# Buffer rebalancing around the PEER expert phase: deeper activation prefetch, extra PSUM banks for the up projection, pipelined key scoring, and relocated gather scratch and accumulator

A Trainium2 kernel in Tile, reviewed for correctness before it was run.

## The reference

~~~python
import math
import jax, jax.numpy as jnp
from jax import lax
import numpy as np
D_MODEL = 1024
BATCH = 1
SEQ = 512
DEPTH = 1
PLE_DIM = 256
ATTN_WIDTH = D_MODEL // 2
CONV_WIDTH = D_MODEL - ATTN_WIDTH
ATTN_HEAD_DIM = 64
N_ATTN_HEADS = ATTN_WIDTH // (2 * ATTN_HEAD_DIM)
ATTN_V_DIM = 2 * ATTN_HEAD_DIM
QK_COLS = N_ATTN_HEADS * 2 * ATTN_HEAD_DIM
V_COLS = N_ATTN_HEADS * ATTN_V_DIM
IN_COLS = 2 * QK_COLS + V_COLS + 2 * CONV_WIDTH
CONV_KERNEL = 31
ROPE_THETA = 10000.0
Q_BLOCK = 128
N_PEER_HEADS = 8
N_KEYS = 128
N_EXPERTS = N_KEYS * N_KEYS
PEER_TOPK = 16
PEER_QUERY_DIM = 256
PEER_HALF = PEER_QUERY_DIM // 2
PEER_CHUNK = 128
EPS = 1e-6
kernel_name = "hymba_conv_diffattn_peer_ple"
def rms_norm(x, g):
    xf = x.astype(jnp.float32)
    y = xf * lax.rsqrt(jnp.mean(xf * xf, axis=-1, keepdims=True) + EPS)
    return (y * g.astype(jnp.float32)).astype(x.dtype)
def layer_norm(x, g, b):
    xf = x.astype(jnp.float32)
    mu = jnp.mean(xf, axis=-1, keepdims=True)
    var = jnp.mean(jnp.square(xf - mu), axis=-1, keepdims=True)
    y = (xf - mu) * lax.rsqrt(var + EPS)
    return (y * g.astype(jnp.float32) + b.astype(jnp.float32)).astype(x.dtype)
def rope(x, pos):
    d = x.shape[-1]
    half = d // 2
    inv_freq = 1.0 / (ROPE_THETA ** (jnp.arange(half, dtype=jnp.float32) * 2.0 / d))
    ang = pos.astype(jnp.float32)[:, None] * inv_freq[None, :]
    cos, sin = jnp.cos(ang), jnp.sin(ang)
    x1, x2 = x[..., :half], x[..., half:]
    return jnp.concatenate([x1 * cos - x2 * sin, x2 * cos + x1 * sin], axis=-1)
def diff_attention(q, k, v, lam, subln_g, lambda_init):
    B, H, _, S, d = q.shape
    pos = jnp.arange(S)
    qf = rope(q.astype(jnp.float32), pos) * (d ** -0.5)
    kf = rope(k.astype(jnp.float32), pos)
    vf = v.astype(jnp.float32)
    nb = S // Q_BLOCK
    qb = jnp.moveaxis(qf.reshape(B, H, 2, nb, Q_BLOCK, d), 3, 0)
    def block(args):
        qblk, i = args
        s = jnp.einsum('bhcqd,bhckd->bhcqk', qblk, kf)
        qpos = i * Q_BLOCK + jnp.arange(Q_BLOCK)
        mask = pos[None, :] <= qpos[:, None]
        s = jnp.where(mask, s, -jnp.inf)
        pr = jax.nn.softmax(s, axis=-1)
        a = pr[:, :, 0] - lam * pr[:, :, 1]
        return jnp.einsum('bhqk,bhkd->bhqd', a, vf)
    out = lax.map(block, (qb, jnp.arange(nb)))
    out = out.transpose(1, 0, 3, 2, 4).reshape(B, S, H, -1)
    out = rms_norm(out, subln_g) * (1.0 - lambda_init)
    return out.reshape(B, S, -1)
def conv_module(cv, cg, w, b, ln_g, ln_b):
    u = cv * jax.nn.sigmoid(cg)
    y = lax.conv_general_dilated(
        u, w[:, None, :].astype(u.dtype), window_strides=(1,),
        padding=[(CONV_KERNEL - 1, 0)], dimension_numbers=('NWC', 'WIO', 'NWC'),
        feature_group_count=CONV_WIDTH) + b
    return jax.nn.silu(layer_norm(y, ln_g, ln_b))
def peer(m, wq, keys, u_tab, v_tab):
    B, S, D = m.shape
    T = B * S
    mf = m.reshape(T, D)
    q = (mf @ wq).reshape(T, N_PEER_HEADS, 2, PEER_HALF)
    s = jnp.einsum('thcd,cnd->thcn', q.astype(jnp.float32), keys.astype(jnp.float32))
    sv, si = lax.top_k(s, PEER_TOPK)
    cand = sv[:, :, 0, :, None] + sv[:, :, 1, None, :]
    cs, ci = lax.top_k(cand.reshape(T, N_PEER_HEADS, PEER_TOPK * PEER_TOPK), PEER_TOPK)
    e1 = jnp.take_along_axis(si[:, :, 0], ci // PEER_TOPK, axis=-1)
    e2 = jnp.take_along_axis(si[:, :, 1], ci % PEER_TOPK, axis=-1)
    hk = N_PEER_HEADS * PEER_TOPK
    experts = (e1 * N_KEYS + e2).reshape(T, hk)
    gates = jax.nn.softmax(cs, axis=-1).reshape(T, hk)
    nc = T // PEER_CHUNK
    def chunk(args):
        xc, ec, gc = args
        u = u_tab[ec]
        a = jnp.einsum('cd,ckd->ck', xc, u).astype(jnp.float32)
        h = jax.nn.gelu(a, approximate=False) * gc
        vv = v_tab[ec]
        return jnp.einsum('ck,ckd->cd', h.astype(vv.dtype), vv)
    y = lax.map(chunk, (mf.reshape(nc, PEER_CHUNK, D), experts.reshape(nc, PEER_CHUNK, hk),
                        gates.reshape(nc, PEER_CHUNK, hk)))
    return y.reshape(B, S, D).astype(m.dtype)
def setup_inputs(seed: int = 0) -> dict:
    key = jax.random.key(seed)
    ks = jax.random.split(key, 24)
    f32 = jnp.float32
    nrm = lambda k, shape, s: jax.random.normal(k, shape, f32) * s
    gain = lambda k, shape: 1.0 + 0.02 * jax.random.normal(k, shape, f32)
    L, D = DEPTH, D_MODEL
    return {
        "x": nrm(ks[0], (BATCH, SEQ, D), 1.0),
        "p": nrm(ks[1], (DEPTH, BATCH, SEQ, PLE_DIM), 1.0),
        "attn_norm_g": gain(ks[2], (L, D)),
        "w_in": nrm(ks[3], (L, D, IN_COLS), D ** -0.5),
        "lambda_q1": nrm(ks[4], (L, ATTN_HEAD_DIM), 0.1),
        "lambda_k1": nrm(ks[5], (L, ATTN_HEAD_DIM), 0.1),
        "lambda_q2": nrm(ks[6], (L, ATTN_HEAD_DIM), 0.1),
        "lambda_k2": nrm(ks[7], (L, ATTN_HEAD_DIM), 0.1),
        "subln_g": gain(ks[8], (L, ATTN_V_DIM)),
        "conv_w": nrm(ks[9], (L, CONV_KERNEL, CONV_WIDTH), CONV_KERNEL ** -0.5),
        "conv_b": nrm(ks[10], (L, CONV_WIDTH), 0.02),
        "conv_ln_g": gain(ks[11], (L, CONV_WIDTH)),
        "conv_ln_b": nrm(ks[12], (L, CONV_WIDTH), 0.02),
        "w_out": nrm(ks[13], (L, D, D), D ** -0.5),
        "ffn_norm_g": gain(ks[14], (L, D)),
        "peer_wq": nrm(ks[15], (L, D, N_PEER_HEADS * PEER_QUERY_DIM), D ** -0.5),
        "peer_keys": nrm(ks[16], (L, 2, N_KEYS, PEER_HALF), PEER_HALF ** -0.5),
        "peer_u": nrm(ks[17], (L, N_EXPERTS, D), D ** -0.5),
        "peer_v": nrm(ks[18], (L, N_EXPERTS, D), N_PEER_HEADS ** -0.5),
        "ple_norm_g": gain(ks[19], (L, D)),
        "ple_w_gate": nrm(ks[20], (L, D, D), D ** -0.5),
        "ple_w_proj": nrm(ks[21], (L, PLE_DIM, D), PLE_DIM ** -0.5),
        "final_norm_g": gain(ks[22], (D,)),
    }
def reference(x, p, attn_norm_g, w_in, lambda_q1, lambda_k1, lambda_q2, lambda_k2, subln_g,
              conv_w, conv_b, conv_ln_g, conv_ln_b, w_out, ffn_norm_g, peer_wq, peer_keys,
              peer_u, peer_v, ple_norm_g, ple_w_gate, ple_w_proj, final_norm_g):
    B, S, D = x.shape
    H, d, dv = N_ATTN_HEADS, ATTN_HEAD_DIM, ATTN_V_DIM
    h = x
    for l in range(DEPTH):
        a = rms_norm(h, attn_norm_g[l])
        z = a @ w_in[l]
        q = z[..., :QK_COLS].reshape(B, S, H, 2, d).transpose(0, 2, 3, 1, 4)
        k = z[..., QK_COLS:2 * QK_COLS].reshape(B, S, H, 2, d).transpose(0, 2, 3, 1, 4)
        v = z[..., 2 * QK_COLS:2 * QK_COLS + V_COLS].reshape(B, S, H, dv).transpose(0, 2, 1, 3)
        c0 = 2 * QK_COLS + V_COLS
        cv = z[..., c0:c0 + CONV_WIDTH]
        cg = z[..., c0 + CONV_WIDTH:]
        lambda_init = 0.8 - 0.6 * math.exp(-0.3 * l)
        lam = (jnp.exp(jnp.sum(lambda_q1[l].astype(jnp.float32) * lambda_k1[l].astype(jnp.float32)))
               - jnp.exp(jnp.sum(lambda_q2[l].astype(jnp.float32) * lambda_k2[l].astype(jnp.float32)))
               + lambda_init)
        attn_out = diff_attention(q, k, v, lam, subln_g[l], lambda_init).astype(h.dtype)
        conv_out = conv_module(cv, cg, conv_w[l], conv_b[l], conv_ln_g[l], conv_ln_b[l]).astype(h.dtype)
        h = h + jnp.concatenate([attn_out, conv_out], axis=-1) @ w_out[l]
        h = h + peer(rms_norm(h, ffn_norm_g[l]), peer_wq[l], peer_keys[l], peer_u[l], peer_v[l])
        e = p[l] @ ple_w_proj[l]
        gate = jax.nn.sigmoid(rms_norm(h, ple_norm_g[l]) @ ple_w_gate[l])
        h = h + e * gate
    return rms_norm(h, final_norm_g)
_drawn_inputs = setup_inputs
def setup_inputs(seed=0):
    import zlib
    import numpy as np
    out = dict(_drawn_inputs(seed))
    spreads = {}
    factors = {'subln_g': 8.811,
     'conv_ln_g': 10.033,
     'conv_ln_b': 19.228,
     'ffn_norm_g': 7.935,
     'ple_norm_g': 200.0,
     'final_norm_g': 22.378}
    for name, (base, spread) in spreads.items():
        noise = np.random.default_rng([zlib.crc32(name.encode()), seed]).standard_normal(out[name].shape)
        drawn = base * np.exp(spread * noise) if base else spread * noise
        out[name] = __import__('jax').numpy.asarray(drawn.astype(out[name].dtype))
    for name, factor in factors.items():
        out[name] = (out[name] * factor).astype(out[name].dtype)
    return out
~~~

## The kernel before

This version passed the check below.

~~~python
import itertools
from contextlib import ExitStack
import numpy as np
import concourse.bass as bass
import concourse.tile as tile
from concourse import mybir
from concourse._compat import with_exitstack
F32 = mybir.dt.float32
F32R = mybir.dt.float32r
BF16 = mybir.dt.bfloat16
F16 = mybir.dt.float16
U32 = mybir.dt.uint32
I32 = mybir.dt.int32
AF = mybir.ActivationFunctionType
OP = mybir.AluOpType
AX = mybir.AxisListType
PSUM = bass.MemoryType.PSUM
S, D = 512, 1024
NT = S // 128
KT = D // 128
H, HD = 4, 64
TAPS = 31
NH, NK, TOPK = 8, 128, 16
HC = 2 * NH
NA = 3
TA = NA * 128
KEEP = 5
DIRECT = [c for c in range(8, 112) if c % 5 == 3]
GC = 8
GT = 32
NG = TA // GT
GB = 16
HG = 4
WARM = 12
MIX = 2
EMB = 8
FIRST, PER = 16, 3
ROWS = 4
ACT_EVERY = 3
GS = 16384.0
EPS = 1e-6
LAMBDA_INIT = 0.2
NEG = -3.0e38
def f32(ap):
    return ap.bitcast(F32)
@with_exitstack
def hymba_layer(ctx: ExitStack, tc: tile.TileContext, I, out):
    nc = tc.nc
    V, A, P, T = nc.vector, nc.scalar, nc.gpsimd, nc.tensor
    def load(dst, src):
        nc.sync.dma_start(dst, src)
    def split(src, hi, lo):
        A.activation(hi, src, AF.Copy)
        V.tensor_tensor(lo, src, f32(hi), op=OP.subtract)
    def mm3(ps, wh, wl, xh, xl, first, last):
        T.matmul(ps, wh, xh, start=first, stop=False)
        T.matmul(ps, wh, xl, start=False, stop=False)
        T.matmul(ps, wl, xh, start=False, stop=last)
    def rsqrt(pool, v, scale, E=V):
        shape = list(v.shape)
        a, y, w = (pool.tile(shape, F32, name="rsq%d" % i, bufs=2) for i in range(3))
        V.tensor_scalar(a, v, scale, EPS, op0=OP.mult, op1=OP.add)
        V.tensor_scalar(w.bitcast(I32), a.bitcast(I32), 1, None, op0=OP.logical_shift_right)
        V.tensor_scalar(y.bitcast(I32), w.bitcast(I32), -1.0, float(0x5F3759DF), op0=OP.mult, op1=OP.add)
        for _ in range(3):
            if shape[1] == 1:
                E.scalar_tensor_tensor(w, y, a, y, op0=OP.mult, op1=OP.mult)
            else:
                E.tensor_tensor(w, y, y, op=OP.mult)
                E.tensor_tensor(w, w, a, op=OP.mult)
            E.tensor_scalar(w, w, -0.5, 1.5, op0=OP.mult, op1=OP.add)
            E.tensor_tensor(y, y, w, op=OP.mult)
        return y
    const = ctx.enter_context(tc.tile_pool(name="const", bufs=1))
    def cload(name, shape, src, pool=None):
        t = (pool or att).tile(shape, F32, name=name)
        load(t, src)
        return t
    psf = tc.alloc_tile_pool(name="psf", bufs=6, space=PSUM)
    def bank():
        return psf.tile([128, 512], F32, name="bank")
    def bank2():
        return psf.tile([128, 512], F32, name="bank2", bufs=2)
    mid = tc.alloc_tile_pool(name="mid", bufs=1)
    cH = mid.tile([128, KT, S], F32R, name="cH")
    cL = mid.tile([128, KT, S], F32R, name="cL")
    cy = mid.tile([128, 4, S], F32, name="cy")
    att = tc.alloc_tile_pool(name="att", bufs=1, side="right")
    inp = tc.alloc_tile_pool(name="inp", bufs=1)
    ones = const.tile([128, 128], F32, name="ones")
    V.memset(ones, 1.0)
    eps = const.tile([128, 1], F32, name="eps")
    V.memset(eps, EPS)
    A.activation(att.tile([128, 1], F32, name="first"), eps, AF.Identity)
    warm = bank2()
    for _ in range(WARM):
        T.matmul(warm[:, 0:128], ones, ones, start=True, stop=True)
    g1 = cload("g1", [128, KT], I["g1"])
    xTs = []
    raw0, hi0, lo0 = (inp.tile([128, KT, 128], d, name=n, bufs=b) for d, n, b in ((F32, "wraw", 3), (F32R, "whi", 2), (F32R, "wlo", 2)))
    for k in range(KT):
        if k in (0, 2):
            load(raw0[:, 2 * k:2 * k + 4], I["w_in"][16, :, 2 * k:2 * k + 4])
        xT = inp.tile([128, S], F32, name="xT", bufs=3)
        load(xT, I["xT"][:, k])
        xTs.append(xT)
    aH = inp.tile([128, KT, S], F32R, name="aH")
    aL = inp.tile([128, KT, S], F32R, name="aL")
    for k in range(KT):
        if k in (0, 2):
            ks = slice(2 * k, 2 * k + 4)
            split(raw0[:, ks], hi0[:, ks], lo0[:, ks])
        A.activation(aH[:, k], xTs[k], AF.Identity, scale=g1[:, k:k + 1])
        V.scalar_tensor_tensor(aL[:, k], xTs[k], g1[:, k:k + 1], f32(aH[:, k]), op0=OP.mult, op1=OP.subtract)
    def weight(src, shape):
        raw = inp.tile(shape, F32, name="wraw", bufs=3)
        load(raw, src)
        hi = inp.tile(shape, F32R, name="whi", bufs=2)
        lo = inp.tile(shape, F32R, name="wlo", bufs=2)
        split(raw, hi, lo)
        return hi, lo
    def proj(i, w=None):
        hi, lo = w or weight(I["w_in"][i], [128, KT, 128])
        ps = bank()
        for k in range(KT):
            mm3(ps, hi[:, k], lo[:, k], aH[:, k], aL[:, k], k == 0, k == KT - 1)
        return ps
    PADW = TAPS - 1
    u = mid.tile([128, 4, PADW + S], F32, name="u")
    V.memset(u[:, :, 0:PADW], 0.0)
    qz = att.tile([128, H, 2, S], F32, name="qz")
    for h in range(H):
        P.memset(qz[64:128, h, 0], 0.0)
        P.memset(qz[0:64, h, 1], 0.0)
    kr = att.tile([128, H, S], F32, name="kr")
    vn = att.tile([128, NT, S], F32, name="vn")
    pgs = proj(12 + 4, (hi0, lo0))
    ident = cload("ident", [128, 128], I["ident"], const)
    iota = cload("iota", [128, 128], I["iota"].to_broadcast([128, 128]), const)
    convw = cload("convw", [128, 4, TAPS], I["convw"], mid)
    convb = cload("convb", [128, 4], I["convb"], mid)
    r1 = att.tile([128, S], F32, name="r1")
    ss = att.tile([128, NT, 2], F32, name="ss")
    for t in range(NT):
        for n in range(2):
            xt = inp.tile([128, S], F32, name="xT", bufs=3)
            load(xt, I["x"][t * 128:t * 128 + 128, n * S:n * S + S])
            A.activation(xt, xt, AF.Square, accum_out=ss[:, t, n:n + 1])
    rn = att.tile([128, NT], F32, name="rn")
    V.tensor_tensor(rn, ss[:, :, 0], ss[:, :, 1], op=OP.add)
    rn = rsqrt(att, rn, 1.0 / D)
    rp = bank2()
    for t in range(NT):
        rb = inp.tile([128, 128], F32, name="rb", bufs=2)
        A.activation(rb, ones, AF.Copy, scale=rn[:, t:t + 1])
        T.matmul(rp[:, t * 128:t * 128 + 128], rb, ident, start=True, stop=True)
    A.activation(r1, rp, AF.Copy)
    for ct in range(4):
        pg = pgs if ct == 0 else proj(12 + 4 + ct)
        sg = inp.tile([128, S], F32, name="sg", bufs=2)
        V.tensor_tensor(sg, pg, r1, op=OP.mult)
        A.activation(sg, sg, AF.Sigmoid)
        pv = proj(12 + ct)
        cvr = inp.tile([128, S], F32, name="cvr", bufs=2)
        V.tensor_tensor(cvr, pv, r1, op=OP.mult)
        V.tensor_tensor(u[:, ct, PADW:], cvr, sg, op=OP.mult)
    perm = cload("perm", [128, 128], I["perm"])
    cos = cload("cos", [128, S], I["cos"])
    sin = cload("sin", [128, S], I["sin"])
    cmask = cload("cmask", [128, 128], I["cmask"])
    clng = cload("clng", [128, 4], I["clng"], mid)
    clnb = cload("clnb", [128, 4], I["clnb"], mid)
    subg = cload("subg", [128, 1], I["subg"])
    lams = cload("lams", [128, 4, HD], I["lams"].to_broadcast([128, 4, HD]))
    maskb = att.tile([128, 128], BF16, name="maskb")
    identb = att.tile([128, 128], BF16, name="identb")
    A.activation(maskb, cmask, AF.Copy)
    A.activation(identb, ident, AF.Copy)
    V.tensor_tensor(cos, cos, r1, op=OP.mult)
    V.tensor_tensor(sin, sin, r1, op=OP.mult)
    lp = att.tile([128, 2, HD], F32, name="lp")
    lam = att.tile([128, 4], F32, name="lam")
    V.tensor_tensor(lp, lams[:, 0::2], lams[:, 1::2], op=OP.mult)
    V.tensor_reduce(lam[:, 0:2], lp, axis=AX.X, op=OP.add)
    A.activation(lam[:, 0:2], lam[:, 0:2], AF.Exp)
    V.tensor_tensor(lam[:, 2:3], lam[:, 1:2], lam[:, 0:1], op=OP.subtract)
    V.tensor_scalar(lam[:, 3:4], lam[:, 2:3], -LAMBDA_INIT, None, op0=OP.add)
    nlam = lam[:, 3:4]
    V.tensor_scalar(subg, subg, 1.0 - LAMBDA_INIT, None, op0=OP.mult)
    vps = [bank() for _ in range(NT)]
    for k2 in range(KT // 2):
        hi, lo = weight(I["w_v"][k2], [128, 2, S])
        for j in range(2):
            k = 2 * k2 + j
            for t in range(NT):
                sl = slice(t * 128, t * 128 + 128)
                mm3(vps[t], aH[:, k, sl], aL[:, k, sl], hi[:, j], lo[:, j], k == 0, k == KT - 1)
    for t in range(NT):
        A.activation(vn[:, t], vps[t], AF.Identity, scale=rn[:, t:t + 1])
    def qk(h):
        for isk in range(2):
            ps = proj(4 * isk + h)
            raw = inp.tile([128, S], F32, name="qraw", bufs=2)
            A.activation(raw, ps, AF.Copy, scale=1.0 if isk else HD ** -0.5)
            pp = bank2()
            T.matmul(pp, perm, raw, start=True, stop=True)
            rot = inp.tile([128, S], F32, name="rot", bufs=2)
            V.tensor_tensor(rot, pp, sin, op=OP.mult)
            V.tensor_tensor(raw, raw, cos, op=OP.mult)
            if isk:
                V.tensor_tensor(kr[:, h], raw, rot, op=OP.add)
            else:
                for c in range(2):
                    sl = slice(c * HD, c * HD + HD)
                    V.tensor_tensor(qz[sl, h, c], raw[sl], rot[sl], op=OP.add)
    zz = att.tile([128, H, NT, 5], F32, name="zz")
    obank, un = {}, {}
    def att_scores(h, t):
        W = (t + 1) * 128
        pr = []
        for c in range(2):
            ps = bank()
            T.matmul(ps[:, :W], qz[:, h, c, t * 128:W], kr[:, h, :W], start=True, stop=False)
            T.matmul(ps[:, t * 128:W], identb, maskb, start=False, stop=True)
            nm = att.tile([128, 1], F32, name="nm", bufs=8)
            V.tensor_reduce(nm, ps[:, :W], axis=AX.X, op=OP.max, negate=True)
            p = att.tile([128, S], F32, name="p%d" % c, bufs=MIX + 2)
            A.activation(p[:, :W], ps[:, :W], AF.Exp, bias=nm, accum_out=zz[:, h, t, c:c + 1])
            pr.append(p)
        un[h, t] = pr
    def att_mix(h, t):
        W = (t + 1) * 128
        z = zz[:, h, t]
        pr = un[h, t]
        V.reciprocal(z[:, 2:4], z[:, 0:2])
        V.tensor_scalar(z[:, 4:5], z[:, 3:4], z[:, 0:1], nlam, op0=OP.mult, op1=OP.mult)
        V.scalar_tensor_tensor(pr[0][:, :W], pr[1][:, :W], z[:, 4:5], pr[0][:, :W], op0=OP.mult, op1=OP.add)
        tp = bank()
        for kb in range(t + 1):
            T.transpose(tp[:, kb * 128:kb * 128 + 128], pr[0][:, kb * 128:kb * 128 + 128], ident)
        aT = att.tile([128, S], F32, name="aT", bufs=2)
        A.activation(aT[:, :W], tp[:, :W], AF.Copy)
        un[h, t] = aT
    def att_value(h, t):
        if t == 0:
            obank[h] = bank2()
        aT = un.pop((h, t))
        for kb in range(t + 1):
            T.matmul(obank[h][:, t * 128:t * 128 + 128], aT[:, kb * 128:kb * 128 + 128],
                     vn[:, kb, h * 128:h * 128 + 128], start=kb == 0, stop=kb == t)
        if t == NT - 1:
            sub_norm(h)
    ob = {}
    def sub_norm(h):
        osb = att.tile([128, NT, 128], F32, name="osb", bufs=2)
        of = att.tile([128, NT], F32, name="of", bufs=2)
        for t in range(NT):
            A.activation(osb[:, t], obank[h][:, t * 128:t * 128 + 128], AF.Square, scale=zz[:, h, t, 2:3], accum_out=of[:, t:t + 1])
        if h < H - 1:
            of = rsqrt(att, of, 1.0 / 128, P)
        else:
            A.activation(of, of, AF.Sqrt, bias=eps, scale=1.0 / 128)
            V.reciprocal(of, of)
        V.tensor_tensor(of, of, zz[:, h, :, 2], op=OP.mult)
        for t in range(NT):
            A.activation(osb[:, t], obank[h][:, t * 128:t * 128 + 128], AF.Copy, scale=of[:, t:t + 1])
        ob[h] = osb
    def head_out(h):
        tp = bank()
        for t in range(NT):
            T.transpose(tp[:, t * 128:t * 128 + 128], ob[h][:, t], ident)
        A.activation(cH[:, h], tp, AF.Identity, scale=subg)
        V.scalar_tensor_tensor(cL[:, h], tp, subg, f32(cH[:, h]), op0=OP.mult, op1=OP.subtract)
    emb = []
    def embed_load():
        pv, wv = (I[i].rearrange("(k p) n -> p k n", p=128) for i in ("pT", "wp"))
        for src in (pv, wv[:, :, 0:512], wv[:, :, 512:]):
            emb.append(inp.tile([128, KT, 128], F32, name="wraw", bufs=3).rearrange("p (k a) c -> p k (a c)", k=2))
            load(emb[-1], src)
    ed = tc.dram_tile([NT, 128, D], F32, name="e_spill")
    def embed(t, n):
        ps = bank()
        for k in range(2):
            T.matmul(ps, emb[0][:, k, t * 128:t * 128 + 128], emb[1 + n][:, k], start=k == 0, stop=k == 1)
        es = inp.tile([128, S], F32, name="cvr", bufs=2)
        A.activation(es, ps, AF.Copy)
        load(ed[t, :, n * 512:n * 512 + 512], es)
    units = [(h, t) for h in range(H) for t in range(NT)]
    qk(0)
    qk(1)
    for i in range(len(units) + MIX + 1):
        if i < len(units):
            h, t = units[i]
            att_scores(h, t)
            if t == NT - 1 and h + 2 < H:
                qk(h + 2)
        if 0 <= i - MIX < len(units):
            att_mix(*units[i - MIX])
        if 0 <= i - MIX - 1:
            h, t = units[i - MIX - 1]
            att_value(h, t)
            if t == 2 and h > 0:
                head_out(h - 1)
        if i == EMB:
            embed_load()
        if 0 <= i - EMB - 1 < 2 * NT:
            embed(*divmod(i - EMB - 1, 2))
    head_out(H - 1)
    inp.release()
    att.release()
    wop = tc.alloc_tile_pool(name="wop", bufs=1, reuse_waits="tile")
    woH, woL = [], []
    for k in range(KT):
        raw = wop.tile([128, D], F32, name="woraw", bufs=2)
        load(raw, I["w_out"][k * 128:(k + 1) * 128])
        woH.append(wop.tile([128, D], F32R, name="woH%d" % k))
        woL.append(wop.tile([128, D], F32R, name="woL%d" % k))
        split(raw, woH[k], woL[k])
    for ct in range(4):
        A.activation(cy[:, ct], u[:, ct, 0:S], AF.Identity, scale=convw[:, ct, 0:1], bias=convb[:, ct:ct + 1])
        for j in range(1, TAPS):
            V.scalar_tensor_tensor(cy[:, ct], u[:, ct, j:j + S], convw[:, ct, j:j + 1], cy[:, ct], op0=OP.mult, op1=OP.add)
    mean = bank2()
    for ct in range(4):
        T.matmul(mean, ones, cy[:, ct], start=ct == 0, stop=ct == 3)
    mu = wop.tile([128, S], F32, name="mu")
    A.activation(mu, mean, AF.Copy, scale=1.0 / 512)
    var = bank2()
    for ct in range(4):
        V.tensor_tensor(cy[:, ct], cy[:, ct], mu, op=OP.subtract)
        sq = wop.tile([128, S], F32, name="csq", bufs=2)
        A.activation(sq, cy[:, ct], AF.Square)
        T.matmul(var, ones, sq, start=ct == 0, stop=ct == 3)
    A.activation(mu, var, AF.Sqrt, bias=eps, scale=1.0 / 512)
    V.reciprocal(mu, mu)
    for ct in range(4):
        V.tensor_tensor(cy[:, ct], cy[:, ct], mu, op=OP.mult)
        A.activation(cy[:, ct], cy[:, ct], AF.Silu, scale=clng[:, ct:ct + 1], bias=clnb[:, ct:ct + 1])
        split(cy[:, ct], cH[:, H + ct], cL[:, H + ct])
    hd = tc.dram_tile([NT, 128, D], F32, name="h1_spill")
    ad = tc.dram_tile([NK - KEEP - len(DIRECT), 128, TA], F32, name="a_spill")
    gd = tc.dram_tile([NG, 128, NK, GT], F32, name="g_spill")
    mB = const.tile([128, D], F32, name="mB")
    bidx = const.tile([128, NH * TOPK], U32, name="bidx")
    bgate = const.tile([128, NH * TOPK], F32, name="bgate")
    mhl = tc.alloc_tile_pool(name="mhl", bufs=1, side="right", reuse_waits="tile")
    mTH = mhl.tile([128, KT, S], F32R, name="mTH")
    mTL = mhl.tile([128, KT, S], F32R, name="mTL")
    op = tc.alloc_tile_pool(name="op", bufs=2, reuse_waits="tile")
    fg = op.tile([128, D], F32, name="fg", bufs=1)
    load(fg, I["fg"].to_broadcast([128, D]))
    pss = {}
    def outp(t, n, k0, k1):
        if k0 == 0:
            pss[t, n] = bank()
        sl = slice(t * 128, t * 128 + 128)
        ns = slice(n * 512, n * 512 + 512)
        for k in range(k0, k1):
            mm3(pss[t, n], cH[:, k, sl], cL[:, k, sl], woH[k][:, ns], woL[k][:, ns], k == 0, k == KT - 1)
    ms = {}
    def norm2(t):
        sl = slice(t * 128, t * 128 + 128)
        xt = op.tile([128, D], F32, name="xt")
        load(xt, I["x"][sl])
        h1 = op.tile([128, D], F32, name="h1")
        for n in range(2):
            ns = slice(n * 512, n * 512 + 512)
            V.tensor_tensor(h1[:, ns], pss[t, n], xt[:, ns], op=OP.add)
        load(hd[t], h1)
        rs = op.tile([128, 2], F32, name="rs")
        for n in range(2):
            ns = slice(n * 512, n * 512 + 512)
            A.activation(xt[:, ns], h1[:, ns], AF.Square, accum_out=rs[:, n:n + 1])
        V.tensor_tensor(rs[:, 0:1], rs[:, 0:1], rs[:, 1:2], op=OP.add)
        inv = rsqrt(op, rs[:, 0:1], 1.0 / D)
        ms[t] = mB if t == NA else op.tile([128, D], F32, name="m")
        for n in range(2):
            ns = slice(n * 512, n * 512 + 512)
            V.scalar_tensor_tensor(ms[t][:, ns], h1[:, ns], inv, fg[:, ns], op0=OP.mult, op1=OP.mult)
    def turn(t):
        sl = slice(t * 128, t * 128 + 128)
        for g in range(2):
            tp = bank2()
            for j in range(4):
                k = 4 * g + j
                T.transpose(tp[:, j * 128:j * 128 + 128], ms[t][:, k * 128:k * 128 + 128], ident)
            tv = tp.rearrange("p (k t) -> p k t", k=4)
            ks = slice(4 * g, 4 * g + 4)
            A.activation(mTH[:, ks, sl], tv, AF.Copy)
            V.tensor_tensor(mTL[:, ks, sl], tv, f32(mTH[:, ks, sl]), op=OP.subtract)
    for k0, k1 in ((0, H - 1), (H - 1, H)):
        for t in range(NA):
            for n in range(2):
                outp(t, n, k0, k1)
    for t in range(NA):
        for n in range(2):
            outp(t, n, H, KT)
        norm2(t)
    for n in range(2):
        outp(NA, n, 0, KT)
    norm2(NA)
    for t in range(NA):
        turn(t)
    turn(NA)
    op.release()
    wop.release()
    mid.release()
    psf.release()
    psu = ctx.enter_context(tc.tile_pool(name="psu", bufs=2, space=PSUM, reuse_waits="tile"))
    psr = tc.alloc_tile_pool(name="psr", bufs=6, space=PSUM, reuse_waits="tile")
    def rbank():
        return psr.tile([128, 512], F32, name="rbank")
    gap = tc.alloc_tile_pool(name="gap", bufs=KEEP, reuse_waits="tile")
    gp = tc.alloc_tile_pool(name="gp", bufs=1, reuse_waits="tile")
    ba = gp.tile([128, NH * TOPK], F32, name="ba")
    bh = gp.tile([128, NH * TOPK], F32, name="bh")
    acc = gp.tile([128, D], F32, name="acc")
    rbp = tc.alloc_tile_pool(name="rbp", bufs=1, side="right", reuse_waits="tile")
    urp = tc.alloc_tile_pool(name="urp", bufs=2, side="right", reuse_waits="tile")
    rt = tc.alloc_tile_pool(name="rt", bufs=1, reuse_waits="tile")
    wqp = tc.alloc_tile_pool(name="wqp", bufs=2, reuse_waits="tile")
    keysT = wqp.tile([128, 2, NK], F32, name="keysT", bufs=1)
    load(keysT, I["keysT"])
    def store(pool, n):
        return (pool.tile([128, n, NH, 2, TOPK], F32, name="sv"), pool.tile([128, n, NH, 2, TOPK], U32, name="si"),
                pool.tile([128, n, NH, TOPK], F32, name="cs"), pool.tile([128, n, NH, TOPK], U32, name="ci"))
    setA, setB = store(rt, NA), store(rbp, 1)
    jrep = rbp.tile([128, TOPK, 128], F16, name="jrep")
    A.activation(jrep, iota[:, 0:TOPK, None].to_broadcast([128, TOPK, 128]), AF.Copy)
    ne1 = rt.tile([128, NA, 128], F32, name="ne1")
    e1T = rt.tile([128, NA, 128], F16, name="e1T")
    e2T = rt.tile([128, NA, 128], F16, name="e2T")
    gTH = rt.tile([128, NA, 128], F16, name="gTH")
    gTL = rt.tile([128, NA, 128], F16, name="gTL")
    irep = rt.tile([128, 128, 2], F16, name="irep")
    A.activation(irep, iota[:, :, None].to_broadcast([128, 128, 2]), AF.Copy)
    def top16(src, vals, idx, n):
        scr = rbp.tile([128, 128], F32, name="tscr", bufs=2)
        V.max(vals[:, 0:8], src)
        V.max_index(idx[:, 0:8], vals[:, 0:8], src)
        V.match_replace(scr[:, :n], vals[:, 0:8], src, NEG)
        V.max(vals[:, 8:16], scr[:, :n])
        V.max_index(idx[:, 8:16], vals[:, 8:16], scr[:, :n])
    NC0, NCAND = 4 * TOPK, 4 * TOPK + 12 * 4
    def pairs(st, t, h):
        sv, si, cs, ci = st
        hs = slice(h, h + HG)
        cand = rbp.tile([128, HG, NCAND], F32, name="cand")
        V.tensor_tensor(cand[:, :, 0:NC0].rearrange("p h (a b) -> p h a b", a=4), sv[:, t, hs, 0, 0:4][:, :, :, None].to_broadcast([128, HG, 4, TOPK]),
                        sv[:, t, hs, 1][:, :, None, :].to_broadcast([128, HG, 4, TOPK]), op=OP.add)
        V.tensor_tensor(cand[:, :, NC0:].rearrange("p h (a b) -> p h b a", a=12), sv[:, t, hs, 0, 4:TOPK][:, :, None, :].to_broadcast([128, HG, 4, 12]),
                        sv[:, t, hs, 1, 0:4][:, :, :, None].to_broadcast([128, HG, 4, 12]), op=OP.add)
        for j in range(HG):
            top16(cand[:, j], cs[:, t, h + j], ci[:, t, h + j], NCAND)
    def decode(st, t):
        sv, si, cs, ci = st
        ef = rbp.tile([128, 3, NH * TOPK], F32, name="ef")
        s16 = rbp.tile([128, 2, TOPK, NH], F16, name="s16")
        V.tensor_copy(s16, si[:, t].rearrange("p h c j -> p c j h"))
        late, fa, fb = (rbp.tile([128, TOPK, NH], F32, name="dc%d" % i) for i in range(3))
        iu = rbp.tile([128, NH, TOPK], U32, name="iu")
        iv = iu.rearrange("p h k -> p k h")
        V.tensor_scalar(late, ci[:, t].rearrange("p h k -> p k h"), float(NC0), None, op0=OP.is_ge)
        for c in range(2):
            if c == 0:
                V.tensor_scalar(iu, ci[:, t], 4, None, op0=OP.logical_shift_right)
                V.tensor_copy(fa, iv)
                V.tensor_scalar(iu, ci[:, t], 2, None, op0=OP.logical_shift_right)
                V.scalar_tensor_tensor(fb, iv, -12.0, fa, op0=OP.add, op1=OP.subtract)
            else:
                V.tensor_scalar(iu, ci[:, t], 15, None, op0=OP.bitwise_and)
                V.tensor_copy(fa, iv)
                V.tensor_scalar(iu, ci[:, t], 3, None, op0=OP.bitwise_and)
                V.tensor_tensor(fb, iv, fa, op=OP.subtract)
            V.tensor_tensor(fb, fb, late, op=OP.mult)
            fi = rbp.tile([128, TOPK, NH], F16, name="fi")
            V.tensor_tensor(fi, fa, fb, op=OP.add)
            eq = rbp.tile([128, TOPK, TOPK, NH], F16, name="eq")
            ev = eq.rearrange("p j k h -> p j (k h)")
            V.tensor_tensor(ev, jrep, fi.rearrange("p k h -> p (k h)")[:, None, :].to_broadcast([128, TOPK, 128]), op=OP.is_equal)
            V.tensor_tensor(eq, eq, s16[:, c][:, :, None, :].to_broadcast([128, TOPK, TOPK, NH]), op=OP.mult)
            for n in (8, 4, 2):
                V.tensor_tensor(ev[:, 0:n], ev[:, 0:n], ev[:, n:2 * n], op=OP.add)
            V.tensor_tensor(ef[:, c], ev[:, 0], ev[:, 1], op=OP.add)
        gt = rbp.tile([128, NH, TOPK], F32, name="gts")
        V.tensor_tensor(gt, cs[:, t], cs[:, t, :, 0:1].to_broadcast([128, NH, TOPK]), op=OP.subtract)
        A.activation(gt, gt, AF.Exp)
        gs = rbp.tile([128, NH], F32, name="gs")
        V.tensor_reduce(gs, gt, axis=AX.X, op=OP.add)
        V.reciprocal(gs, gs)
        V.tensor_tensor(ef[:, 2].rearrange("p (k h) -> p h k", h=NH), gt, gs[:, :, None].to_broadcast([128, NH, TOPK]), op=OP.mult)
        return ef
    def decodeA(t):
        ef = decode(setA, t)
        tp = rbank()
        for c in range(3):
            T.transpose(tp[:, c * 128:c * 128 + 128], ef[:, c], ident)
        A.activation(ne1[:, t], tp[:, 0:128], AF.Copy, scale=-1.0)
        A.activation(e1T[:, t], tp[:, 0:128], AF.Copy)
        A.activation(e2T[:, t], tp[:, 128:256], AF.Copy)
        A.activation(gTH[:, t], tp[:, 256:384], AF.Copy, scale=GS)
        V.scalar_tensor_tensor(gTL[:, t], tp[:, 256:384], GS, gTH[:, t], op0=OP.mult, op1=OP.subtract)
    def routeB():
        ef = decode(setB, 0)
        V.tensor_copy(bgate, ef[:, 2])
        V.scalar_tensor_tensor(bidx, ef[:, 0], float(NK), ef[:, 1], op0=OP.mult, op1=OP.add)
    def new_row():
        return gp.tile([128, D], F32, name="row", bufs=4)
    def sparse(i):
        j = i % 128
        row = new_row()
        P.indirect_dma_start(out=row, out_offset=None, in_=I["u"] if i < 128 else I["v"],
                             in_offset=bass.IndirectOffsetOnAxis(ap=bidx[:, j:j + 1], axis=0))
        if i < 128:
            scr = gp.tile([128, D], F32, name="scr")
            tc.keep_in_program_order(V.scalar_tensor_tensor(scr, row, 1.0, mB, op0=OP.mult, op1=OP.mult, accum_out=ba[:, j:j + 1]))
            if j % 32 == 31:
                js = slice(j - 31, j + 1)
                A.activation(bh[:, js], ba[:, js], AF.Gelu)
                V.tensor_tensor(bh[:, js], bh[:, js], bgate[:, js], op=OP.mult)
        elif j == 0:
            V.tensor_scalar(acc, row, bh[:, 0:1], None, op0=OP.mult)
        else:
            tc.keep_in_program_order(V.scalar_tensor_tensor(acc, row, bh[:, j:j + 1], acc, op0=OP.mult, op1=OP.add))
    ga = {}
    spilled = {c: i for i, c in enumerate(c for c in range(KEEP, NK) if c not in DIRECT)}
    first = list(range(KEEP)) + list(spilled)
    EARLY = len(first)
    def up(c):
        raw = urp.tile([128, KT, 128], F32, name="uraw", bufs=4)
        load(raw, I["ut"][c])
        hi = urp.tile([128, KT, 128], F32R, name="uhi", bufs=3)
        lo = urp.tile([128, KT, 128], F32R, name="ulo", bufs=3)
        A.activation(hi, raw, AF.Copy)
        (P if c in first[:FIRST] else V).tensor_tensor(lo, raw, f32(hi), op=OP.subtract)
        ps = psu.tile([128, 512], F32, name="ups")
        for k in range(KT):
            mm3(ps[:, :TA], hi[:, k], lo[:, k], mTH[:, k, :TA], mTL[:, k, :TA], k == 0, k == KT - 1)
        if c in spilled:
            av = urp.tile([128, TA], F32, name="av")
            A.activation(av, ps[:, :TA], AF.Gelu)
            load(ad[spilled[c]], av)
        else:
            ga[c] = gap.tile([128, TA], F32, name="ga")
            A.activation(ga[c], ps[:, :TA], AF.Gelu)
    for h in range(NH):
        for c in range(2):
            raw = wqp.tile([128, KT, 128], F32, name="qraw", bufs=3)
            load(raw, I["wq"][2 * h + c])
            hi = wqp.tile([128, KT, 128], F32R, name="qhi")
            lo = wqp.tile([128, KT, 128], F32R, name="qlo")
            A.activation(hi, raw, AF.Copy)
            P.tensor_tensor(lo, raw, f32(hi), op=OP.subtract)
            ps = rbank()
            for k in range(KT):
                mm3(ps, hi[:, k], lo[:, k], mTH[:, k], mTL[:, k], k == 0, k == KT - 1)
            qT = wqp.tile([128, S], F32, name="qT")
            A.activation(qT, ps, AF.Copy)
            sp = rbank()
            for t in range(NT):
                T.matmul(sp[:, t * 128:t * 128 + 128], qT[:, t * 128:t * 128 + 128], keysT[:, c], start=True, stop=True)
            top16(sp[:, NA * 128:], setB[0][:, 0, h, c], setB[1][:, 0, h, c], 128)
            for t in range(NA):
                top16(sp[:, t * 128:t * 128 + 128], setA[0][:, t, h, c], setA[1][:, t, h, c], 128)
        if h % HG == HG - 1:
            pairs(setB, 0, h + 1 - HG)
    wqp.release()
    gst = tc.alloc_tile_pool(name="gst", bufs=2, reuse_waits="tile")
    nu, nxt = 0, 0
    def more(n):
        nonlocal nu
        while n > 0 and nu < EARLY:
            up(first[nu])
            nu += 1
            n -= 1
    def rows(n):
        nonlocal nxt
        while n > 0 and nxt < 128:
            sparse(nxt)
            nxt += 1
            n -= 1
    routeB()
    more(FIRST)
    for t in range(NA):
        for h in range(0, NH, HG):
            pairs(setA, t, h)
            rows(2)
        decodeA(t)
        rows(2)
        more(4)
        for b in range(128 // GT):
            stage = gst.tile([128, NK, GT], F32, name="stage")
            for g in range(GT // GB):
                tk = b * GT + g * GB
                more(PER)
                rows(ROWS)
                sh = [128, GB // 2, 128, 2]
                def pairwise(v):
                    return v[:, t, tk:tk + GB].rearrange("p (g i) -> p g i", i=2)[:, :, None, :].to_broadcast(sh)
                it = irep[:, None].to_broadcast(sh)
                if (tk // GB + t * (128 // GB)) % ACT_EVERY == ACT_EVERY - 1:
                    o1 = gst.tile([128, GB, 128], F16, name="o1", bufs=2)
                    for j in range(GB):
                        A.activation(o1[:, j], iota, AF.Abs, bias=ne1[:, t, tk + j:tk + j + 1])
                    A.activation(o1, o1, AF.Relu, bias=ones[:, 0:1], scale=-1.0)
                    pick1 = [o1[:, j] for j in range(GB)]
                else:
                    o1 = gst.tile(sh, F16, name="o1", bufs=2)
                    V.tensor_tensor(o1, it, pairwise(e1T), op=OP.is_equal)
                    pick1 = [o1[:, j // 2, :, j % 2] for j in range(GB)]
                eq = gst.tile(sh, F16, name="eq2", bufs=1)
                o2 = gst.tile([128, 2] + sh[1:], F16, name="o2")
                V.tensor_tensor(eq, it, pairwise(e2T), op=OP.is_equal)
                V.tensor_tensor(o2[:, 0], eq, pairwise(gTH), op=OP.mult)
                V.tensor_tensor(o2[:, 1], eq, pairwise(gTL), op=OP.mult)
                for q in range(GB // 4):
                    gb = rbank()
                    for j in range(4):
                        jj = 4 * q + j
                        for i in range(2):
                            T.matmul(gb[:, j * 128:j * 128 + 128], o2[:, i, jj // 2, :, jj % 2], pick1[jj], start=i == 0, stop=i == 1)
                    t0 = g * GB + 4 * q
                    A.activation(stage[:, :, t0:t0 + 4].rearrange("p e t -> p t e"),
                                 gb.rearrange("p (t e) -> p t e", t=4), AF.Copy, scale=1.0 / GS)
            load(gd[t * (128 // GT) + b], stage)
    gst.release()
    rt.release()
    psr.release()
    psy = tc.alloc_tile_pool(name="psy", bufs=1, space=PSUM, reuse_waits="tile")
    ex = tc.alloc_tile_pool(name="ex", bufs=2, reuse_waits="tile")
    xr = tc.alloc_tile_pool(name="xr", bufs=2, reuse_waits="tile")
    y = [[psy.tile([128, 512], F32, name="y%d%d" % (t, n)) for n in range(2)] for t in range(NA)]
    gt = {}
    def down_prep(c):
        if c % GC == 0:
            gt[c // GC] = xr.tile([128, NG, GC, GT], F32, name="gt")
            load(gt[c // GC], gd[:, :, c:c + GC, :].rearrange("g p c t -> p g c t"))
        raw = xr.tile([128, D], F32, name="vraw", bufs=3)
        load(raw, I["v"][c * 128:c * 128 + 128])
        hi = ex.tile([128, D], F32R, name="vhi")
        lo = ex.tile([128, D], F32R, name="vlo")
        split(raw, hi, lo)
        hf = xr.tile([128, TA], F32, name="hf")
        hH = ex.tile([128, TA], F32R, name="hH")
        hL = ex.tile([128, TA], F32R, name="hL")
        V.tensor_tensor(hf.rearrange("p (g t) -> p g t", g=NG), ga.pop(c).rearrange("p (g t) -> p g t", g=NG), gt[c // GC][:, :, c % GC], op=OP.mult)
        split(hf, hH, hL)
        return hi, lo, hH, hL
    def down(c, t, hi, lo, hH, hL):
        sl = slice(t * 128, t * 128 + 128)
        for w, x, l in ((hH, hi, False), (hH, lo, False), (hL, hi, True)):
            for n in range(2):
                T.matmul(y[t][n], w[:, sl], x[:, n * 512:n * 512 + 512], start=c == 0 and w is hH and x is hi,
                         stop=c == NK - 1 and l)
    def ple(t, h2, pool, pbank):
        n_ = pool.tile([128, D], F32, name="n", bufs=1)
        rs = gp.tile([128, 4], F32, name="rs2", bufs=2)
        A.activation(n_, h2, AF.Square, accum_out=rs[:, 0:1])
        V.scalar_tensor_tensor(n_, h2, rsqrt(gp, rs[:, 0:1], 1.0 / D), pg, op0=OP.mult, op1=OP.mult)
        yield
        nH, nL = (pool.tile([128, KT, 128], F32R, name=i) for i in ("nH", "nL"))
        for g in range(2):
            tp = pbank()
            for j in range(4):
                k = 4 * g + j
                T.transpose(tp[:, j * 128:j * 128 + 128], n_[:, k * 128:k * 128 + 128], ident)
            split(tp.rearrange("p (k t) -> p k t", k=4), nH[:, 4 * g:4 * g + 4], nL[:, 4 * g:4 * g + 4])
        et = pool.tile([128, D], F32, name="et", bufs=1)
        load(et, ed[t])
        yield
        end = t == NA - 1
        cuts = (0, 512, 768, 1024) if end else (0, 512, 1024)
        for n in range(len(cuts) - 1):
            ns = slice(cuts[n], cuts[n + 1])
            gps = pbank()[:, 0:cuts[n + 1] - cuts[n]]
            for k in range(KT):
                mm3(gps, nH[:, k], nL[:, k], wgH[:, k, ns], wgL[:, k, ns], k == 0, k == KT - 1)
            sg = pool.tile([128, 512], F32, name="sg", bufs=1)[:, 0:cuts[n + 1] - cuts[n]]
            A.activation(sg, gps, AF.Sigmoid)
            V.tensor_tensor(sg, sg, et[:, ns], op=OP.mult)
            V.tensor_tensor(h2[:, ns], h2[:, ns], sg, op=OP.add)
            A.activation(et[:, ns], h2[:, ns], AF.Square, accum_out=rs[:, 1 + n:2 + n])
            if end:
                V.tensor_tensor(n_[:, ns], h2[:, ns], fin[:, ns], op=OP.mult)
            if n > 0:
                V.tensor_tensor(rs[:, 1 + n:2 + n], rs[:, 1 + n:2 + n], rs[:, n:n + 1], op=OP.add)
            yield
        inv = rsqrt(gp, rs[:, n + 1:n + 2], 1.0 / D)
        if end:
            V.tensor_scalar(h2[:, 0:512], n_[:, 0:512], inv, None, op0=OP.mult)
            A.activation(h2[:, 512:], n_[:, 512:], AF.Copy, scale=inv)
        for n in range(2):
            ns = slice(n * 512, n * 512 + 512)
            if not end:
                V.scalar_tensor_tensor(h2[:, ns], h2[:, ns], inv, fin[:, ns], op0=OP.mult, op1=OP.mult)
            load(out[t * 128:t * 128 + 128, ns], h2[:, ns])
        yield
    more(EARLY)
    NU = NK - 24
    nxt0 = nxt
    def weight(c):
        return c + 1 + sum(n <= c + KEEP for n in DIRECT)
    def sched(c):
        return nxt0 + (256 - nxt0) * weight(c) / weight(NU + 10)
    def ups():
        return psu.tile([128, 512], F32, name="ups")
    h2 = [None] * NT
    for c in range(NK):
        if KEEP + c in DIRECT:
            up(KEEP + c)
        elif KEEP + c < NK:
            ga[KEEP + c] = gap.tile([128, TA], F32, name="ga")
            load(ga[KEEP + c], ad[spilled[KEEP + c]])
        parts = down_prep(c)
        if c < NK - 2:
            for t in range(NA):
                down(c, t, *parts)
        elif c == NK - 2:
            last = parts
        while nxt < 256 and nxt < sched(c):
            sparse(nxt)
            nxt += 1
        if c == NU - 1:
            urp.release()
            rbp.release()
            mhl.release()
            tw = tc.alloc_tile_pool(name="tw", bufs=1, side="right", reuse_waits="tile")
            wgH = tw.tile([128, KT, D], F32R, name="wgH")
            wgL = tw.tile([128, KT, D], F32R, name="wgL")
            pg = tw.tile([128, D], F32, name="pg")
            load(pg, I["pg"].to_broadcast([128, D]))
            fin = tw.tile([128, D], F32, name="fin")
            load(fin, I["fin"].to_broadcast([128, D]))
        if NU <= c < NU + 2 * KT and (c - NU) % 2 == 0:
            k = (c - NU) // 2
            raw = tw.tile([128, D], F32, name="et")
            load(raw, I["wg"][k * 128:(k + 1) * 128])
            split(raw, wgH[:, k], wgL[:, k])
        if c == NU + 12:
            assert nxt == 256
            h1 = new_row()
            load(h1, hd[NA])
            V.tensor_tensor(acc, acc, h1, op=OP.add)
            gB = ple(NA, acc, tw, ups)
            next(gB)
            for t in range(NA):
                h2[t] = new_row()
                load(h2[t], hd[t])
        if c == NU + 14:
            next(gB)
    xr.release()
    tl = tc.alloc_tile_pool(name="tl", bufs=2, reuse_waits="tile")
    gens = []
    banks = itertools.cycle((t, n) for t in range(NA) for n in range(2))
    def tbank():
        return psy.tile([128, 512], F32, name="y%d%d" % next(banks))
    for t in range(NA):
        down(NK - 2, t, *last)
        down(NK - 1, t, *parts)
        for n in range(2):
            ns = slice(n * 512, n * 512 + 512)
            V.tensor_tensor(h2[t][:, ns], h2[t][:, ns], y[t][n], op=OP.add)
        gens.append(ple(t, h2[t], tl, tbank))
    next(gens[0])
    for g in gB:
        pass
    for i in range(11):
        for t in range(NA):
            if i >= 2 * t:
                next(gens[t], None)
    tl.release()
    ex.release()
    gp.release()
    psy.release()
    gap.release()
    tw.release()
def _arrays(a):
    c = np.ascontiguousarray
    w = a["w_in"][0].reshape(KT, 128, 2560)
    t = {
        "x": c(a["x"][0]),
        "xT": c(a["x"][0].T.reshape(KT, 128, S).transpose(1, 0, 2)),
        "w_in": c(w.reshape(KT, 128, 20, 128).transpose(2, 1, 0, 3)),
        "w_v": c(w[:, :, 1024:1536].reshape(KT // 2, 2, 128, S).transpose(0, 2, 1, 3)),
        "g1": c(a["attn_norm_g"][0].reshape(KT, 128).T),
        "lams": c(np.stack([a["lambda_q1"][0], a["lambda_k1"][0], a["lambda_q2"][0], a["lambda_k2"][0]])[None]),
        "subg": c(a["subln_g"][0][:, None]),
        "convw": c(a["conv_w"][0].T.reshape(4, 128, TAPS).transpose(1, 0, 2)),
        "convb": c(a["conv_b"][0].reshape(4, 128).T),
        "clng": c(a["conv_ln_g"][0].reshape(4, 128).T),
        "clnb": c(a["conv_ln_b"][0].reshape(4, 128).T),
        "w_out": c(a["w_out"][0]),
        "fg": c(a["ffn_norm_g"]),
        "wq": c(a["peer_wq"][0].reshape(KT, 128, HC, 128).transpose(2, 1, 0, 3)),
        "keysT": c(a["peer_keys"][0].transpose(2, 0, 1)),
        "u": c(a["peer_u"][0]),
        "ut": c(a["peer_u"][0].reshape(NK, 128, KT, 128).transpose(0, 3, 2, 1)),
        "v": c(a["peer_v"][0]),
        "pg": c(a["ple_norm_g"]),
        "wg": c(a["ple_w_gate"][0]),
        "wp": c(a["ple_w_proj"][0]),
        "pT": c(a["p"][0, 0].T),
        "fin": c(a["final_norm_g"][None]),
    }
    f = np.float32
    inv = (f(1.0) / f(10000.0) ** (np.arange(32, dtype=f) * f(2.0) / f(HD))).astype(f)
    ang = np.arange(S, dtype=f)[:, None] * inv[None]
    cs, sn = np.cos(ang).T.astype(f), np.sin(ang).T.astype(f)
    t["cos"] = c(np.concatenate([cs] * 4))
    t["sin"] = c(np.concatenate([-sn, sn] * 2))
    i = np.arange(128)
    t["perm"] = (i[:, None] == (i[None] ^ 32)).astype(f)
    t["ident"] = np.eye(128, dtype=f)
    t["iota"] = i[None].astype(f)
    t["cmask"] = np.where(i[None] <= i[:, None], f(0), f(NEG)).astype(f)
    return t
def kernel(**inputs):
    import concourse.bacc as bacc
    from concourse.bass_utils import run_bass_kernel_spmd
    nc = bacc.Bacc("TRN2", target_bir_lowering=False, num_devices=1)
    arrays = _arrays({k: np.asarray(v) for k, v in inputs.items()})
    I = {k: nc.dram_tensor("in_%s" % k, v.shape, F32, kind="ExternalInput").ap() for k, v in arrays.items()}
    out = nc.dram_tensor("out_0_dram", (S, D), F32, kind="ExternalOutput").ap()
    with tile.TileContext(nc) as tc:
        hymba_layer(tc, I, out)
    r = run_bass_kernel_spmd(nc, [{"in_%s" % k: v for k, v in arrays.items()}], core_ids=[0])
    return r.results[0]["out_0_dram"].reshape(1, S, D)
~~~

## The change

The change aims to keep the tensor engine busier through the PEER routing and up-projection phases. Key scoring runs one query block behind the query projection. Every third early up projection borrows a bank from the routing pool, and the raw-weight, spill and kept-activation buffers each grow by one slot. The space comes from computing the sparse dot product in place in the gathered row and from allocating `acc` only when the down phase begins.

~~~diff
--- before.py
+++ after.py
@@ -23,9 +23,9 @@
 NH, NK, TOPK = 8, 128, 16
 HC = 2 * NH
 NA = 3
 TA = NA * 128
-KEEP = 5
+KEEP = 6
 DIRECT = [c for c in range(8, 112) if c % 5 == 3]
 GC = 8
 GT = 32
 NG = TA // GT
@@ -413,9 +413,8 @@
     gap = tc.alloc_tile_pool(name="gap", bufs=KEEP, reuse_waits="tile")
     gp = tc.alloc_tile_pool(name="gp", bufs=1, reuse_waits="tile")
     ba = gp.tile([128, NH * TOPK], F32, name="ba")
     bh = gp.tile([128, NH * TOPK], F32, name="bh")
-    acc = gp.tile([128, D], F32, name="acc")
     rbp = tc.alloc_tile_pool(name="rbp", bufs=1, side="right", reuse_waits="tile")
     urp = tc.alloc_tile_pool(name="urp", bufs=2, side="right", reuse_waits="tile")
     rt = tc.alloc_tile_pool(name="rt", bufs=1, reuse_waits="tile")
     wqp = tc.alloc_tile_pool(name="wqp", bufs=2, reuse_waits="tile")
@@ -511,10 +510,9 @@
         row = new_row()
         P.indirect_dma_start(out=row, out_offset=None, in_=I["u"] if i < 128 else I["v"],
                              in_offset=bass.IndirectOffsetOnAxis(ap=bidx[:, j:j + 1], axis=0))
         if i < 128:
-            scr = gp.tile([128, D], F32, name="scr")
-            tc.keep_in_program_order(V.scalar_tensor_tensor(scr, row, 1.0, mB, op0=OP.mult, op1=OP.mult, accum_out=ba[:, j:j + 1]))
+            tc.keep_in_program_order(V.scalar_tensor_tensor(row, row, 1.0, mB, op0=OP.mult, op1=OP.mult, accum_out=ba[:, j:j + 1]))
             if j % 32 == 31:
                 js = slice(j - 31, j + 1)
                 A.activation(bh[:, js], ba[:, js], AF.Gelu)
                 V.tensor_tensor(bh[:, js], bh[:, js], bgate[:, js], op=OP.mult)
@@ -525,25 +523,38 @@
     ga = {}
     spilled = {c: i for i, c in enumerate(c for c in range(KEEP, NK) if c not in DIRECT)}
     first = list(range(KEEP)) + list(spilled)
     EARLY = len(first)
+    third = first[2:EARLY - 8:3]
     def up(c):
-        raw = urp.tile([128, KT, 128], F32, name="uraw", bufs=4)
+        raw = urp.tile([128, KT, 128], F32, name="uraw", bufs=5)
         load(raw, I["ut"][c])
         hi = urp.tile([128, KT, 128], F32R, name="uhi", bufs=3)
         lo = urp.tile([128, KT, 128], F32R, name="ulo", bufs=3)
         A.activation(hi, raw, AF.Copy)
         (P if c in first[:FIRST] else V).tensor_tensor(lo, raw, f32(hi), op=OP.subtract)
-        ps = psu.tile([128, 512], F32, name="ups")
+        ps = rbank() if c in third else psu.tile([128, 512], F32, name="ups")
         for k in range(KT):
             mm3(ps[:, :TA], hi[:, k], lo[:, k], mTH[:, k, :TA], mTL[:, k, :TA], k == 0, k == KT - 1)
         if c in spilled:
-            av = urp.tile([128, TA], F32, name="av")
+            av = urp.tile([128, TA], F32, name="av", bufs=3)
             A.activation(av, ps[:, :TA], AF.Gelu)
             load(ad[spilled[c]], av)
         else:
             ga[c] = gap.tile([128, TA], F32, name="ga")
             A.activation(ga[c], ps[:, :TA], AF.Gelu)
+    def keys(h, c, ps):
+        qT = wqp.tile([128, S], F32, name="qT")
+        A.activation(qT, ps, AF.Copy)
+        sp = rbank()
+        for t in range(NT):
+            T.matmul(sp[:, t * 128:t * 128 + 128], qT[:, t * 128:t * 128 + 128], keysT[:, c], start=True, stop=True)
+        top16(sp[:, NA * 128:], setB[0][:, 0, h, c], setB[1][:, 0, h, c], 128)
+        for t in range(NA):
+            top16(sp[:, t * 128:t * 128 + 128], setA[0][:, t, h, c], setA[1][:, t, h, c], 128)
+        if c and h % HG == HG - 1:
+            pairs(setB, 0, h + 1 - HG)
+    scored = None
     for h in range(NH):
         for c in range(2):
             raw = wqp.tile([128, KT, 128], F32, name="qraw", bufs=3)
             load(raw, I["wq"][2 * h + c])
@@ -553,18 +564,12 @@
             P.tensor_tensor(lo, raw, f32(hi), op=OP.subtract)
             ps = rbank()
             for k in range(KT):
                 mm3(ps, hi[:, k], lo[:, k], mTH[:, k], mTL[:, k], k == 0, k == KT - 1)
-            qT = wqp.tile([128, S], F32, name="qT")
-            A.activation(qT, ps, AF.Copy)
-            sp = rbank()
-            for t in range(NT):
-                T.matmul(sp[:, t * 128:t * 128 + 128], qT[:, t * 128:t * 128 + 128], keysT[:, c], start=True, stop=True)
-            top16(sp[:, NA * 128:], setB[0][:, 0, h, c], setB[1][:, 0, h, c], 128)
-            for t in range(NA):
-                top16(sp[:, t * 128:t * 128 + 128], setA[0][:, t, h, c], setA[1][:, t, h, c], 128)
-        if h % HG == HG - 1:
-            pairs(setB, 0, h + 1 - HG)
+            if scored:
+                keys(*scored)
+            scored = h, c, ps
+    keys(*scored)
     wqp.release()
     gst = tc.alloc_tile_pool(name="gst", bufs=2, reuse_waits="tile")
     nu, nxt = 0, 0
     def more(n):
@@ -629,8 +634,9 @@
     psy = tc.alloc_tile_pool(name="psy", bufs=1, space=PSUM, reuse_waits="tile")
     ex = tc.alloc_tile_pool(name="ex", bufs=2, reuse_waits="tile")
     xr = tc.alloc_tile_pool(name="xr", bufs=2, reuse_waits="tile")
     y = [[psy.tile([128, 512], F32, name="y%d%d" % (t, n)) for n in range(2)] for t in range(NA)]
+    acc = ex.tile([128, D], F32, name="acc", bufs=1)
     gt = {}
     def down_prep(c):
         if c % GC == 0:
             gt[c // GC] = xr.tile([128, NG, GC, GT], F32, name="gt")
~~~

## The check

The check is the build for the chip, then a run in the instruction-level simulator with its race detector on. The run must end, and the outputs must be finite and agree with the reference within bounds. The ways it can end:

A. it passes
B. a data race: two accesses to the same memory (SBUF, PSUM or DRAM) that nothing orders, a PSUM bank conflict among them
C. a semaphore race: a wait that different increments can meet, or an increment or clear that is not ordered with a wait and can change what the wait sees
D. deadlock or hang: instructions wait on each other for ever, whether the build finds the cycle, the simulator stops, or the run times out
E. NaN or inf turns up in an output or on the way
F. wrong values: finite, but they differ from the reference by more than the check allows
G. a read of memory that was never written or still holds another tile's data, or an access out of bounds
H. the build refuses the kernel: no space, an operand or instruction that the hardware rules do not allow, or a check of the builder such as low-precision accumulation
I. the chip stops the program with an error

## The review, before the run

**Pool lifetime of `rbank()` inside `up`.** This place deserves the least trust. `more(EARLY)` runs again after `psr.release()`, so no chunk in `third` may still be pending then.
- With KEEP=6, DIRECT has 21 entries and `spilled` has 122−21=101. `first` has 107 entries, so EARLY=107.
- Calls before the release are `more(FIRST)`=16, `more(4)`×3=12 and `more(PER)`×3×4×2=72, which is 100 in total. Indices 0..99 are therefore done.
- `third = first[2:EARLY - 8:3]` is `first[2:99:3]`, whose highest index is 98. The seven remaining chunks use `psu`.
- DIRECT chunks never appear in `first`, so the late `up(KEEP + c)` also uses `psu`.

**PSUM.** `psu` has 2 banks and `psr` has 6, which is 8. A borrowed bank has the same [128,512] F32 shape. Its first matmul has `start` at k==0, only `:TA` is read, and the Gelu drains it. Each borrowed bank is freed by work belonging to its own `up`, so in-order first writes of the `rbank` tag create no cycle.

**Key pipelining.** The bank order becomes ps0, ps1, sp0, ps2, sp1 and so on, which fits six slots. The trailing `keys(*scored)` comes before `wqp.release()`, so `qT` and `keysT` are live. `if c and h % HG == HG - 1` fires once per four heads, after c=1 has filled `setB`, as before. `scored` carries the right h, c and ps.

**`acc`.** `rows` stops at `nxt < 128`, and 38×3=114 rows are issued there. The first accumulator write (i=128) can only come from the main loop, after `acc = ex.tile(...)`. Its memory overlays the released `rt`/`gst` space, with reuse tracked as for `vhi`. `ex.release()` comes after generator `gB` is exhausted and the output stores are issued. At c=NU+10, `sched` gives exactly 114+142=256, so the assertion at NU+12 holds.

**In-place product.** `V.scalar_tensor_tensor(row, row, 1.0, mB, ...)` has identical input and output patterns, so there is no shifted overlap. The modified row is not read again, and `ba` receives the same sum. The next gather into that slot waits for the row's release by this instruction.

**KEEP.** `gap` has six slots for ga[0..5]. At trip c, the write of ga[6+c] waits for the multiply in `down_prep(c)`, which appears later in the code. The earlier version had the same dependency with five slots. That multiply does not need the waiting tile, so the scheduler can place it first. The DIRECT case at c=2 (`up(8)`) holds a `ups` bank while it waits, and `down_prep(2)` needs no `ups` bank. The last direct chunk, 108, falls at c=102, before `urp.release()` at c=103. `ad` has 128−6−21=101 planes, matching `spilled`.

**SBUF, bytes per partition.** The tightest phase is the one with `gst`.
- Left: const 6688, gap 9216, gp 17664, rt 14336, gst 61440.
- Right: mhl 32768, rbp 18976, urp 49664.
- The total is 210752, against 211776 before: −8192 for `scr` and `acc`, +1536 for gap, +5632 for `uraw` and `av`. This fits under the roughly 208 KiB usable that the Trainium skill's SBUF page gives.
- The down phase rises to about 201536, with `acc` in `ex`. `tw` needs 88064 in the 101408 freed on the right. `tl` needs 26624 in the 39936 freed by `xr`.

**Other checks.**
- `first` is the same list as before, so the GpSimd/Vector choice by `first[:FIRST]` is unchanged.
- The `av` store and the later `ad` load still go through the tracked DRAM tile.
- Operand dtypes, PSUM access engines and the order of sums are unchanged, so numerics should match the earlier version.
- There are no manual semaphores, and every gathered row is fully written before it is read.

The remaining doubt is scheduler behaviour when the `rbank` tag couples the up projections to gate building. With in-order tags, each such wait points to earlier work.

Chances: A 93%, B 1%, C 0.5%, D 2%, E 0.5%, F 0.5%, G 0.5%, H 1.5%, I 0.5%.

Forecast: A

## The result

The version passed the check. It also gave the right result on a Trainium2 chip.

## An earlier try

An earlier version of this change deadlocked:

~~~text
DeadlockException: Deadlock detected!
  line 830, in kernel: with tile.TileContext(nc) as tc:
~~~

From that version to this one:

~~~diff
--- before.py
+++ after.py
@@ -635,7 +635,7 @@
     ex = tc.alloc_tile_pool(name="ex", bufs=2, reuse_waits="tile")
     xr = tc.alloc_tile_pool(name="xr", bufs=2, reuse_waits="tile")
     y = [[psy.tile([128, 512], F32, name="y%d%d" % (t, n)) for n in range(2)] for t in range(NA)]
-    acc = xr.tile([128, D], F32, name="acc", bufs=1)
+    acc = ex.tile([128, D], F32, name="acc", bufs=1)
     gt = {}
     def down_prep(c):
         if c % GC == 0:
~~~

## Which parts matter

Each of these was run through the same check:

- the change without its part at lines 417 to 516 (from `acc = gp.tile([128, D], F32, name="acc")`) of the kernel before: was refused by the build ("ValueError: Not enough space for pool "gst" with 60 kb per partition, max_allocated=0 in MemoryType.SB. There was 54.03125 kb per partition left /   Pool allocated at kernel.py:575 /   line 833, in kernel: hymba_layer(tc, I, out)")

## Why

Two places are decided by a run: the home of `acc` and the SBUF space.

**`acc` and pool lifetime.** The final line is `acc = ex.tile([128, D], F32, name="acc", bufs=1)`. The earlier try differed only in using `xr.tile`, and the build stopped with "DeadlockException: Deadlock detected!". The message names no tile, so the cycle below is read from the code.

In code order, `xr.release()` comes first and `tl` is opened in the freed space. `next(gens[0])` then makes the first write into `tl`: `A.activation(n_, h2, AF.Square, accum_out=rs[:, 0:1])`. After it, `for g in gB:` runs the rest of the generator built by `ple(NA, acc, tw, ups)`. That part still adds into `acc` and stores it to `out`.
- With `acc` in `xr`, the waiter is the write of `n_` if that tile lies over `acc`. The holder is `acc`, whose last use stands later in code.
- The holder also depends on the waiter. The same activation that writes `n_` produces `rs`, which feeds `rsqrt(gp, ...)` of `gens[0]`. The last `rsqrt(gp, ...)` of `gB` uses the same `rsq%d` tags, and tiles of one tag are first written in code order.
- In that case `gB` waits for `gens[0]`, and `gens[0]` waits for `gB`.

In `ex` the space is handed back at `ex.release()`, after all generators have run, and `tl` never lies over `acc`.

**SBUF.** Without the part that removes `acc` and `scr` from `gp`, the build refused `gst`: "There was 54.03125 kb per partition left" against 60 kb. Counting the pools gives 157,504 bytes besides `gst` in that variant. Adding 55,328 puts the limit near 212,832 bytes. The passing version uses 210,752 in that phase, leaving about 2,080. A sixth `uraw` slot of 4,096 bytes would not fit by this count (not run).

**In-place product.** Removing `scr` relies on `V.scalar_tensor_tensor(row, row, 1.0, mB, ...)`. Input and output patterns are identical, only `ba` is read afterwards, and the next gather into that slot waits for the release of `row`.

**Borrowed banks.** `up` takes `rbank()` when `c in third`. The calls before `psr.release()` process 16 + 12 + 72 = 100 chunks of `first`, indices 0 to 99. With `EARLY` = 107, `first[2:EARLY - 8:3]` ends at index 98. Dropping the upper bound would include 101 and 104, which `more(EARLY)` handles after the pool is gone (not run).

**Key scoring.** `scored = h, c, ps` holds one bank across one trip. The closing `keys(*scored)` stands before `wqp.release()`. `if c and h % HG == HG - 1` calls `pairs` only after both halves of four heads are in `setB`.

**`KEEP`.** In code order, the write of `ga[KEEP + c]` (a load, or the Gelu of a direct chunk) precedes the multiply in `down_prep(c)` that frees its slot. That multiply needs nothing from the waiting tile, so no cycle closes. `KEEP` and the buffer counts of `gap` and the spill list change together.

The evidence does not settle which `tl` tile lay over `acc`. It does not separate the effect of `third`, the key pipelining or the buffer counts, and it shows no timing.

## On a chip

The version gave the right result on a Trainium2 chip, so values are not left open for that run. Neither result shows whether the larger buffers and borrowed banks save time. For overlapping operands, the Trainium skill's Vector engine page gives a measurement only for a shifted single-source copy, so the exactly in-place product rests on the code and on that chip result.

## The review in hindsight

The forecast was right. The deciding step was the one on `acc`: "`ex.release()` comes after generator `gB` is exhausted and the output stores are issued." The earlier try differed only in keeping `acc` in `xr`, and it deadlocked. The byte count also held: 210,752 with the part and 8,192 more without it agrees with the refusal of `gst`.

One count was wrong without changing the outcome: by its tags `tw` needs 92,160 bytes, not 88064, which still fits in the 101408 freed on the right. The review gave its least trust to `rbank()` inside `up`, and its closing doubt to the `rbank` tag. What it said of the pool of `acc` was right, but brief. It did not set `xr.release()`, `next(gens[0])` and `for g in gB:` in order, which together with the shared `rsq%d` tags would have suggested that the neighbouring pool can fail. The space margin, about 2 KiB, was left to be read off a total and a limit.

## What to carry to other kernels

When a tile moves to another pool, find its last use in code, generators included, and compare that with the release of the new pool. If a pool opened in the freed space is written before that last use, look for a path back from that write to the last use, such as a shared tag whose tiles are first written in code order. When one change both frees and spends SBUF, add up every live pool in the tightest phase, because the freeing part may be what lets the rest build.
